# Feed-forward gate stage: the split of the gated product into its high and low parts becomes a scheduled event of its own

A Trainium2 kernel in raw Bass, reviewed for correctness before it was run.

## The reference

~~~python
import jax
import jax.numpy as jnp
from jax import lax
import numpy as np
D_MODEL = 2048
BATCH = 1
SEQ = 256
DEPTH = 2
CHUNK = 64
MEM_TOKENS = 256
EPS = 1e-6
NEG_INF = -1e30
GROUP_WIDTH = D_MODEL // 4
MIX_WIDTH = 4 * GROUP_WIDTH
MLA_HEADS = 4
MLA_NOPE = 128
MLA_ROPE = 64
MLA_V = GROUP_WIDTH // MLA_HEADS
MLA_Q_LORA = 384
MLA_KV_LORA = 128
ROPE_THETA = 10000.0
Q_BLOCK = 128
SGU_HEADS = 4
SGU_HEAD_DIM = GROUP_WIDTH // SGU_HEADS
SGU_BLOCK = 128
CONV_WIDTH = GROUP_WIDTH
CONV_K = 3
SWA_HEAD_DIM = 64
SWA_Q_HEADS = GROUP_WIDTH // SWA_HEAD_DIM
SWA_KV_HEADS = 2
SWA_WINDOW = 128
SWA_WINDOW_CHUNKS = SWA_WINDOW // CHUNK
T5_BUCKETS = 32
T5_MAX_DISTANCE = 128
X_HEADS = 4
X_HEAD_DIM = 128
X_WIDTH = X_HEADS * X_HEAD_DIM
FFN_DIM = 5632
FFN_CONV_K = 3
COLS_MLA = MLA_Q_LORA + MLA_KV_LORA + MLA_ROPE
COLS_SGU = 2 * GROUP_WIDTH
COLS_CONV = 3 * CONV_WIDTH
COLS_SWA = (SWA_Q_HEADS + 2 * SWA_KV_HEADS) * SWA_HEAD_DIM
IN_COLS = COLS_MLA + COLS_SGU + COLS_CONV + COLS_SWA
kernel_name = "chunk_causal_hybrid_head_group_trunk"
def rms_norm(x, g):
    xf = x.astype(jnp.float32)
    y = xf * lax.rsqrt(jnp.mean(xf * xf, axis=-1, keepdims=True) + EPS)
    return (y * g.astype(jnp.float32)).astype(x.dtype)
def layer_norm(x, g, b):
    xf = x.astype(jnp.float32)
    mu = jnp.mean(xf, axis=-1, keepdims=True)
    xc = xf - mu
    var = jnp.mean(xc * xc, axis=-1, keepdims=True)
    y = xc * lax.rsqrt(var + EPS) * g.astype(jnp.float32) + b.astype(jnp.float32)
    return y.astype(x.dtype)
def rope(x, positions):
    half = x.shape[-1] // 2
    inv_freq = ROPE_THETA ** (-jnp.arange(half, dtype=jnp.float32) / half)
    ang = positions.astype(jnp.float32)[:, :, None, None] * inv_freq
    cos, sin = jnp.cos(ang), jnp.sin(ang)
    xf = x.astype(jnp.float32)
    x1, x2 = xf[..., :half], xf[..., half:]
    return jnp.concatenate([x1 * cos - x2 * sin, x2 * cos + x1 * sin], axis=-1).astype(x.dtype)
def causal_dwconv(x, w):
    K = w.shape[0]
    S = x.shape[1]
    xp = jnp.pad(x, ((0, 0), (K - 1, 0), (0, 0)))
    y = w[K - 1] * x
    for k in range(K - 1):
        y = y + w[k] * xp[:, k:k + S]
    return y
def chunk_causal_attention(q, k, v, scale):
    B, S, H, Dk = q.shape
    Dv = v.shape[-1]
    nq = S // Q_BLOCK
    qb = q.reshape(B, nq, Q_BLOCK, H, Dk).transpose(1, 0, 2, 3, 4)
    key_chunk = jnp.arange(S) // CHUNK
    def one_block(args):
        qi, i = args
        s = jnp.einsum('bqhd,bkhd->bhqk', qi, k, preferred_element_type=jnp.float32) * scale
        q_chunk = (i * Q_BLOCK + jnp.arange(Q_BLOCK)) // CHUNK
        mask = key_chunk[None, :] <= q_chunk[:, None]
        s = jnp.where(mask[None, None], s, NEG_INF)
        p = jax.nn.softmax(s, axis=-1).astype(v.dtype)
        return jnp.einsum('bhqk,bkhd->bqhd', p, v)
    out = lax.map(one_block, (qb, jnp.arange(nq)))
    return out.transpose(1, 0, 2, 3, 4).reshape(B, S, H, Dv)
def mla_mixer(z, positions, q_norm, w_uq, kv_norm, w_ukv):
    B, S, _ = z.shape
    cq, ckv, kr = jnp.split(z, [MLA_Q_LORA, MLA_Q_LORA + MLA_KV_LORA], axis=-1)
    q = (rms_norm(cq, q_norm) @ w_uq).reshape(B, S, MLA_HEADS, MLA_NOPE + MLA_ROPE)
    kv = (rms_norm(ckv, kv_norm) @ w_ukv).reshape(B, S, MLA_HEADS, MLA_NOPE + MLA_V)
    q_nope, q_pe = jnp.split(q, [MLA_NOPE], axis=-1)
    k_nope, v = jnp.split(kv, [MLA_NOPE], axis=-1)
    q_pe = rope(q_pe, positions)
    k_pe = rope(kr[:, :, None, :], positions)
    q = jnp.concatenate([q_nope, q_pe], axis=-1)
    k = jnp.concatenate([k_nope, jnp.broadcast_to(k_pe, (B, S, MLA_HEADS, MLA_ROPE))], axis=-1)
    o = chunk_causal_attention(q, k, v, (MLA_NOPE + MLA_ROPE) ** -0.5)
    return o.reshape(B, S, MLA_HEADS * MLA_V)
def sgu_mixer(z, ln_g, ln_b, w_s, b_s):
    B, S, _ = z.shape
    u, v = jnp.split(jax.nn.gelu(z, approximate=False), 2, axis=-1)
    nb = S // SGU_BLOCK
    v = layer_norm(v.reshape(B, nb, SGU_BLOCK, SGU_HEADS, SGU_HEAD_DIM), ln_g, ln_b)
    pos_chunk = np.arange(SGU_BLOCK) // CHUNK
    mask = jnp.asarray(pos_chunk[None, :] <= pos_chunk[:, None])
    w = jnp.where(mask[None], w_s, 0)
    sv = jnp.einsum('hij,bnjhc->bnihc', w, v) + b_s.T[:, :, None]
    return u * sv.reshape(B, S, GROUP_WIDTH)
def conv_mixer(z, conv_w):
    b_gate, c_gate, val = jnp.split(z, 3, axis=-1)
    return b_gate * causal_dwconv(c_gate * val, conv_w)
def t5_bucket(rel):
    nb = T5_BUCKETS // 2
    max_exact = nb // 2
    n = np.abs(rel)
    large = max_exact + (np.log(np.maximum(n, 1) / max_exact) / np.log(T5_MAX_DISTANCE / max_exact)
                         * (nb - max_exact)).astype(np.int32)
    large = np.minimum(large, nb - 1)
    return (rel > 0).astype(np.int32) * nb + np.where(n < max_exact, n, large).astype(np.int32)
def t5_band_bias(table):
    band = SWA_WINDOW_CHUNKS * CHUNK
    rel = np.arange(band)[None, :] - (SWA_WINDOW_CHUNKS - 1) * CHUNK - np.arange(CHUNK)[:, None]
    bucket = jnp.asarray(t5_bucket(rel))
    return jnp.transpose(table[bucket], (2, 0, 1))
def swa_sink_mixer(z, sinks, bias):
    B, S, _ = z.shape
    nc = S // CHUNK
    W = SWA_WINDOW_CHUNKS
    G = SWA_Q_HEADS // SWA_KV_HEADS
    qd = SWA_Q_HEADS * SWA_HEAD_DIM
    kd = SWA_KV_HEADS * SWA_HEAD_DIM
    q, k, v = jnp.split(z, [qd, qd + kd], axis=-1)
    q = q.reshape(B, nc, CHUNK, SWA_KV_HEADS, G, SWA_HEAD_DIM)
    k = k.reshape(B, nc, CHUNK, SWA_KV_HEADS, SWA_HEAD_DIM)
    v = v.reshape(B, nc, CHUNK, SWA_KV_HEADS, SWA_HEAD_DIM)
    def band(t):
        tp = jnp.pad(t, ((0, 0), (W - 1, 0), (0, 0), (0, 0), (0, 0)))
        return jnp.concatenate([tp[:, s:s + nc] for s in range(W)], axis=2)
    kb, vb = band(k), band(v)
    s = jnp.einsum('bnqkgd,bnjkd->bnkgqj', q, kb, preferred_element_type=jnp.float32) * SWA_HEAD_DIM ** -0.5
    s = s + bias.reshape(SWA_KV_HEADS, G, CHUNK, W * CHUNK).astype(jnp.float32)
    key_chunk = np.arange(nc)[:, None] - (W - 1) + np.arange(W * CHUNK)[None, :] // CHUNK
    valid = jnp.asarray(key_chunk >= 0)
    s = jnp.where(valid[None, :, None, None, None, :], s, NEG_INF)
    sink = jnp.broadcast_to(sinks.astype(jnp.float32).reshape(SWA_KV_HEADS, G)[None, None, :, :, None, None],
                            s.shape[:-1] + (1,))
    p = jax.nn.softmax(jnp.concatenate([s, sink], axis=-1), axis=-1)[..., :-1]
    o = jnp.einsum('bnkgqj,bnjkd->bnqkgd', p.astype(vb.dtype), vb)
    return o.reshape(B, S, qd)
def memory_cross_attention(x, mem, g_x, g_m, w_q, w_kv, w_o):
    B, S, _ = x.shape
    M = mem.shape[1]
    q = (rms_norm(x, g_x) @ w_q).reshape(B, S, X_HEADS, X_HEAD_DIM)
    kv = (rms_norm(mem, g_m) @ w_kv).reshape(B, M, 2, X_HEADS, X_HEAD_DIM)
    k, v = kv[:, :, 0], kv[:, :, 1]
    s = jnp.einsum('bqhd,bkhd->bhqk', q, k, preferred_element_type=jnp.float32) * X_HEAD_DIM ** -0.5
    p = jax.nn.softmax(s, axis=-1).astype(v.dtype)
    o = jnp.einsum('bhqk,bkhd->bqhd', p, v).reshape(B, S, X_WIDTH)
    return o @ w_o
def conv_gated_ffn(x, g, w_up, conv_w, w_down):
    h = causal_dwconv(rms_norm(x, g) @ w_up, conv_w)
    gate, up = jnp.split(h, 2, axis=-1)
    return (jax.nn.silu(gate) * up) @ w_down
def setup_inputs(seed: int = 0) -> dict:
    key = jax.random.key(seed)
    k = jax.random.split(key, 27)
    f32 = jnp.float32
    L = DEPTH
    def nrm(kk, shape, scale):
        return jax.random.normal(kk, shape, f32) * scale
    def gain(kk, shape):
        return 1.0 + 0.05 * jax.random.normal(kk, shape, f32)
    x = nrm(k[0], (BATCH, SEQ, D_MODEL), 1.0)
    mem = nrm(k[1], (BATCH, MEM_TOKENS, D_MODEL), 1.0)
    offsets = jax.random.randint(k[2], (BATCH, 1), 0, 1024, dtype=jnp.int32)
    positions = offsets + jnp.arange(SEQ, dtype=jnp.int32)[None, :]
    return {
        "x": x,
        "mem": mem,
        "positions": positions,
        "attn_norm": gain(k[3], (L, D_MODEL)),
        "w_in": nrm(k[4], (L, D_MODEL, IN_COLS), D_MODEL ** -0.5),
        "mla_q_norm": gain(k[5], (L, MLA_Q_LORA)),
        "mla_w_uq": nrm(k[6], (L, MLA_Q_LORA, MLA_HEADS * (MLA_NOPE + MLA_ROPE)), MLA_Q_LORA ** -0.5),
        "mla_kv_norm": gain(k[7], (L, MLA_KV_LORA)),
        "mla_w_ukv": nrm(k[8], (L, MLA_KV_LORA, MLA_HEADS * (MLA_NOPE + MLA_V)), MLA_KV_LORA ** -0.5),
        "sgu_ln_g": gain(k[9], (L, SGU_HEADS, SGU_HEAD_DIM)),
        "sgu_ln_b": nrm(k[10], (L, SGU_HEADS, SGU_HEAD_DIM), 0.02),
        "sgu_w_s": nrm(k[11], (L, SGU_HEADS, SGU_BLOCK, SGU_BLOCK), SGU_BLOCK ** -0.5),
        "sgu_b_s": 1.0 + nrm(k[12], (L, SGU_HEADS, SGU_BLOCK), 0.1),
        "conv_w": nrm(k[13], (L, CONV_K, CONV_WIDTH), CONV_K ** -0.5),
        "swa_sinks": nrm(k[14], (L, SWA_Q_HEADS), 0.5),
        "rel_bias_table": nrm(k[15], (T5_BUCKETS, SWA_Q_HEADS), 0.3),
        "w_out": nrm(k[16], (L, MIX_WIDTH, D_MODEL), MIX_WIDTH ** -0.5),
        "cross_norm": gain(k[17], (L, D_MODEL)),
        "mem_norm": gain(k[18], (L, D_MODEL)),
        "w_cq": nrm(k[19], (L, D_MODEL, X_WIDTH), D_MODEL ** -0.5),
        "w_ckv": nrm(k[20], (L, D_MODEL, 2 * X_WIDTH), D_MODEL ** -0.5),
        "w_co": nrm(k[21], (L, X_WIDTH, D_MODEL), X_WIDTH ** -0.5),
        "ffn_norm": gain(k[22], (L, D_MODEL)),
        "w_up": nrm(k[23], (L, D_MODEL, 2 * FFN_DIM), D_MODEL ** -0.5),
        "ffn_conv_w": nrm(k[24], (L, FFN_CONV_K, 2 * FFN_DIM), FFN_CONV_K ** -0.5),
        "w_down": nrm(k[25], (L, FFN_DIM, D_MODEL), FFN_DIM ** -0.5),
        "final_norm": gain(k[26], (D_MODEL,)),
    }
def reference(x, mem, positions, attn_norm, w_in, mla_q_norm, mla_w_uq, mla_kv_norm, mla_w_ukv,
              sgu_ln_g, sgu_ln_b, sgu_w_s, sgu_b_s, conv_w, swa_sinks, rel_bias_table, w_out,
              cross_norm, mem_norm, w_cq, w_ckv, w_co, ffn_norm, w_up, ffn_conv_w, w_down, final_norm):
    rel_bias = t5_band_bias(rel_bias_table)
    splits = [COLS_MLA, COLS_MLA + COLS_SGU, COLS_MLA + COLS_SGU + COLS_CONV]
    for l in range(DEPTH):
        z = rms_norm(x, attn_norm[l]) @ w_in[l]
        z_mla, z_sgu, z_conv, z_swa = jnp.split(z, splits, axis=-1)
        mixed = jnp.concatenate([
            mla_mixer(z_mla, positions, mla_q_norm[l], mla_w_uq[l], mla_kv_norm[l], mla_w_ukv[l]),
            sgu_mixer(z_sgu, sgu_ln_g[l], sgu_ln_b[l], sgu_w_s[l], sgu_b_s[l]),
            conv_mixer(z_conv, conv_w[l]),
            swa_sink_mixer(z_swa, swa_sinks[l], rel_bias),
        ], axis=-1)
        x = x + mixed @ w_out[l]
        x = x + memory_cross_attention(x, mem, cross_norm[l], mem_norm[l], w_cq[l], w_ckv[l], w_co[l])
        x = x + conv_gated_ffn(x, ffn_norm[l], w_up[l], ffn_conv_w[l], w_down[l])
    return rms_norm(x, final_norm)
_drawn_inputs = setup_inputs
def setup_inputs(seed=0):
    import zlib
    import numpy as np
    out = dict(_drawn_inputs(seed))
    spreads = {}
    factors = {'mla_q_norm': 8.0,
     'mla_kv_norm': 7.124,
     'sgu_ln_g': 3.11,
     'sgu_ln_b': 7.801,
     'swa_sinks': 8.0,
     'cross_norm': 8.0,
     'mem_norm': 5.749}
    for name, (base, spread) in spreads.items():
        noise = np.random.default_rng([zlib.crc32(name.encode()), seed]).standard_normal(out[name].shape)
        drawn = base * np.exp(spread * noise) if base else spread * noise
        out[name] = jnp.asarray(drawn.astype(out[name].dtype))
    for name, factor in factors.items():
        out[name] = (out[name] * factor).astype(out[name].dtype)
    return out
~~~

## The kernel before

This version passed the check below.

Parts that the change does not touch are left out, as marked.

~~~python
from contextlib import ExitStack
import numpy as np
import concourse.bass as bass
from concourse import mybir
F32 = mybir.dt.float32
F32R = mybir.dt.float32r
BF16 = mybir.dt.bfloat16
I32 = mybir.dt.int32
ACT = mybir.ActivationFunctionType
ALU = mybir.AluOpType
AX_X = mybir.AxisListType.X
P = 128
D, S, DEPTH, CHUNK, MEM = 2048, 256, 2, 64, 256
GROUP = D // 4
Q_LORA, KV_LORA, ROPE, NOPE = 384, 128, 64, 128
FFN = 5632
EPS, NEG = 1e-6, -1e30
BUCKETS, MAX_DISTANCE, SWA_HEADS = 32, 128, 8
KD = D // P
KF = FFN // P
BLOCKS = S // P
MLA_SCALE = float((NOPE + ROPE) ** -0.5)
SWA_SCALE = float(64 ** -0.5)
X_SCALE = float(128 ** -0.5)
TPC = 8
CW = TPC * P
RING = 4
LEAD = 3
X_PARTS = 4
BANKS = 4
# ... lines 31 to 39 left out
def stream():
# ... lines 41 to 53 left out
    cross += [Job("cross_o", i, "mixed", 4) for i in range(KD)]
    up = [Job("up", i, "h", KD) for i in range(2 * KF)]
    down = [Job("down", i, "hidden", KF) for i in range(KD)]
    return mixers, out, cross, up, down
class Chunk:
    def __init__(self, c, pos):
# ... lines 60 to 64 left out
def chunked(jobs, c0, tiles0, ragged=False):
    chunks, tiles = [], tiles0
    for job in jobs:
        for t in range(job.tiles):
            if not chunks or chunks[-1].tiles == TPC or (ragged and t == 0):
                chunks.append(Chunk(c0 + len(chunks), c0 + len(chunks)))
                chunks[-1].tiles_before = tiles
# ... lines 72 to 74 left out
def plan():
    mixers, out, cross, up, down = stream()
    sections, c, tiles = [], 0, 0
    for name, jobs, body, ragged in (("mixers", mixers, None, False), ("w_out", out, 4, False),
                                     ("cross", cross, None, False), ("up_first", up[:4], None, False),
                                     ("up", up[4:], 4, False), ("down", down, 4, True)):
        turns = 1 if body is None else len(jobs) // body
        chunks, after = chunked(jobs[: len(jobs) // turns], c, tiles, ragged)
        sections.append((name, chunks, turns))
        c += len(chunks) * turns
        tiles += (after - tiles) * turns
    byc = {ch.c: ch for _, chunks, _ in sections for ch in chunks}
    end_of = {job.key: ch.c for _, chunks, _ in sections for ch in chunks for job, t in ch.parts}
    def at(c, *event):
        byc[c].extras.append(event)
    at(0, "stat", "x")
    first = end_of["swa_v", 0] + 2
    for s in range(8 + 3):
        at(first + 2 * s - s // 4, "attend", "swa", s)
    at(end_of["key_rope", 1] + 1, "stat", "cq")
    at(end_of["key_rope", 1] + 2, "stat", "ckv")
    first = end_of["sgu_v", 0] + 1
    for step in range(4):
        at(first + step, "sgu_norm", step)
    for i in range(4):
        at(max(first + 5 + 2 * i, end_of["sgu_u", i] + 1), "sgu_mix", i)
    first = end_of["mla_v", 0] + 1
    for s in range(4 + 3):
        at(first + 2 * s, "attend", "mla", s)
    memory = end_of["mem_k", 0] - 1
    at(memory - 10, "mem_squares")
    for n in range(4):
        at(memory - 4 + n, "mem_split", 4 * n)
    at(memory, "stat", "mem")
    at(end_of["cross_q", 0] - 1, "stat", "x2")
    first = end_of["cross_q", 3] + 1
    for s, c_s in enumerate((0, 1, 2, 4, 5, 7, 7)):
        at(first + c_s, "attend", "cross", s)
    at(end_of["up", 0] - 1, "stat", "x3")
    for i in range(7):
        at(end_of["up", i] + 1, "ffn_conv", i)
        at(end_of["up", i] + 2, "ffn_gate", i)
    slot = 0
    for name, chunks, turns in sections:
        start = slot
        for ch in chunks:
            for job, t in ch.parts:
                if t == job.tiles - 1:
                    job.slot = slot
                    slot += 2 if job.wide else 1
            for e in ch.extras:
                if e[0] == "stat":
                    byc[ch.c].extras[byc[ch.c].extras.index(e)] = (*e, slot)
                    slot += 1
        if turns > 1:
            assert (slot - start) % BANKS == 0 and len(chunks) % RING == 0
            slot = start + (slot - start) * turns
    assert c % RING == 0
    return sections, c, tiles, slot
SECTIONS, CHUNKS, TILES, SLOTS = plan()
FFN_TAIL = [("ffn_conv", 2 * KF - 1), ("ffn_gate", 2 * KF - 1)]
SLOT_PAD = -SLOTS % BANKS
UNITS = {"swa": 8, "mla": 4, "cross": 4}
class Here:
    def __init__(self):
        self.phase, self.layer, self.turn, self.loop = "before", 0, 0, None
class Signal:
    def __init__(self, sem, name, book, here):
        self.sem, self.name, self.here = sem, name, here
        self.old, self.new = book.get(name, {}), {}
        self.count = self.entry = 0
    def tick(self, *key):
        self.count += 1
        key = ("at", self.here.phase, self.here.loop, key)
        assert key not in self.new, (self.name, key)
        self.new[key] = self.count
        return self.sem, 1
    def value(self, count, loop):
        h, before, layer = self.here, self.old.get("before", 0), self.old.get("layer", 0)
        if h.phase == "before":
            return count
        if h.phase == "after":
            return before + DEPTH * layer + count
        v = h.layer * layer + (before + count)
        return v + h.turn * self.old.get(("turn", loop), 0) if loop else v
    def at(self, *key, straight=False, back=False):
        loop = None if straight else self.here.loop
        count = self.named(loop, key)
        return self.sem, self.value(count - (self.old.get(("turn", loop), 0) if back else 0), loop)
    def at_last_turn(self, loop, *key):
        return self.sem, self.value(self.named(loop, key) + self.old.get(("more turns", loop), 0), None)
    def named(self, loop, key):
        key = ("at", self.here.phase, loop, key)
        count = self.new.get(key) or self.old.get(key)
        assert count or not self.old, (self.name, key)
        return count or 1
    def last(self):
        return self.sem, self.value(self.count, self.here.loop)
    def before_layer(self, less=0):
        return self.sem, self.value(-less if self.old else 0, None)
# ... lines 175 to 178 left out
    def leave(self, loop, turns):
        if self.count != self.entry:
            self.new["turn", loop] = self.count - self.entry
            self.count = self.entry + (self.count - self.entry) * turns
            self.new["end", loop] = self.count
            self.new["more turns", loop] = self.new["turn", loop] * (turns - 1)
    def phase_ends(self, phase):
        if self.count:
            self.new[phase] = self.count
        self.count = 0
def write_program(nc, book, xT_d, memT_d, pos_d, w_attn_d, w_up_d, w_down_d, small_d, sgu_d, table_d,
# ... lines 190 to 192 left out
    with ExitStack() as ctx:
# ... lines 194 to 204 left out
        hidden_base = top[0]
        hidden = place("hidden", [P, KF, 2, S], F32R)
        hidden_end = top[0]
        ident = place("ident", [P, P])
# ... lines 209 to 218 left out
        padded = place("padded", [P, 2, 2 + S])
        tapped = place("tapped", [P, 2, S])
        small = place("small", [P, small_d.shape[2]])
        tiny = place("tiny", [P, 64])
# ... lines 223 to 256 left out
        G_CQ, G_CKV, G_CROSS, G_FFN, G_NEXT, G_MEM = 0, 3, 4, 20, 36, 52
        SINKS, CONV_W, FFN_W = 68, 76, 88
        MAX, BIAS, SUM, SINK, BN, RSTD = 0, 4, 8, 12, 16, 56
        bank = [ctx.enter_context(nc.psum_tensor(f"bank{i}", [P, 2, S], F32)) for i in range(BANKS)]
        scores = [ctx.enter_context(nc.psum_tensor(f"scores{i}", [P, 2, 2 * P], F32)) for i in range(2)]
        turned = ctx.enter_context(nc.psum_tensor("turned", [P, 4, P], F32))
        heads_out = ctx.enter_context(nc.psum_tensor("heads_out", [P, 4, P], F32))
        bias_banks = [t[:, :, :].rearrange("p a s -> p (a s)") for t in (*scores, turned)]
        def signal(name):
            s = Signal(ctx.enter_context(nc.semaphore(name)), name, book, here)
            signals.append(s)
            return s
        sem = lambda name: ctx.enter_context(nc.semaphore(name))
# ... lines 270 to 272 left out
        LO_CREDIT, BANK_CREDIT, TILE_CREDIT = RING, BANKS, 1
# ... lines 274 to 277 left out
        stat_summed, scored, probs_turned, heads_summed, sgu_mixed, bias_laid = map(
            signal, ("stat_summed", "scored", "probs_turned", "heads_summed", "sgu_mixed", "bias_laid"))
        half_copied, rooted, exped, turned_copied, part_hi, gelued, tapped_last, roped = map(
            signal, ("half_copied", "rooted", "exped", "turned_copied", "part_hi", "gelued", "tapped_last", "roped"))
        added, scaled, stat_ready, softmax, part_lo, sgu_ready, convolved, setup = map(
            signal, ("added", "scaled", "stat_ready", "softmax", "part_lo", "sgu_ready", "convolved", "setup"))
        squared, tile_squared = map(signal, ("squared", "tile_squared"))
        block = ctx.enter_context(nc.Block())
# ... lines 286 to 288 left out
        def chunk_no(ch, body):
            v = here.layer * CHUNKS + ch.c
            return v + here.turn * body if here.loop else v
        def sections(eng, visit, extra):
            for name, chunks, turns in SECTIONS:
                if turns == 1:
                    for ch in chunks:
                        visit(ch, 0)
                    continue
                with eng.Fori(0, turns) as turn:
                    here.loop, here.turn = name, turn
                    for s in signals:
                        s.enter()
                    for ch in chunks:
                        visit(ch, len(chunks))
                for s in signals:
                    s.leave(name, turns)
                here.loop, here.turn = None, 0
                if name == "up":
                    for event in FFN_TAIL:
                        extra(*event)
        def program(eng, before, visit, after, extra=lambda *event: None, layer_end=lambda: None):
# ... lines 311 to 326 left out
        def tiles_at(count):
            v = here.layer * TILES + count + TILE_CREDIT
            return v + here.turn * tiles_in_body[here.loop] if here.loop else v
        def tiles_to(job, ch):
            last = max(n for n, (j, t) in enumerate(ch.parts) if j is job)
# ... lines 332 to 334 left out
        def slot_count(slot, body_jobs):
            v = here.layer * (SLOTS + SLOT_PAD) + slot
            return v + here.turn * body_jobs if here.loop else v
        def index(job):
            return here.turn * 4 + job.i if here.loop else job.i
        def up_tick(signal, what, i):
            if here.loop and i < 4:
                return signal.at(what, i + 4, back=True)
            if not here.loop and i >= 4:
                return signal.at_last_turn("up", what, i % 4 + 4)
            return signal.at(what, i)
        tiles_in = {}
# ... lines 347 to 396 left out
        def _(pe):
# ... lines 398 to 407 left out
            def source_ready(job, t, ch):
# ... lines 409 to 411 left out
                if kind == "swa_qk":
                    pe.wait_ge(*part_lo.before_layer(KD - 1 - t))
                elif kind == "mla_q" and t == 0:
                    pe.wait_ge(*part_lo.at("latent", 2))
                elif kind == "mla_k":
                    pe.wait_ge(*part_lo.at("latent", 3))
                elif kind == "mem_k" and t % 4 == 0:
                    pe.wait_ge(*part_lo.at("mem", t + 3))
                elif kind == "w_out" and t == 0:
                    for key in (("swa", 7), ("mla", 3), ("sgu", 3), ("conv", 3)):
                        pe.wait_ge(*part_lo.at(*key, straight=True))
                elif kind == "cross_q" and t >= KD - 2:
                    pe.wait_ge(*part_lo.loop_end("w_out", KD - 1 - t))
                elif kind == "cross_q" and t == 0:
                    pe.wait_ge(*part_lo.loop_end("w_out", 2))
                elif kind == "cross_o" and t % 2 == 0:
                    pe.wait_ge(*part_lo.at("cross", t + 1))
                elif kind == "up" and t >= KD - 4:
                    pe.wait_ge(*part_lo.at("cross_o", t))
                elif kind == "up" and t == 0:
                    pe.wait_ge(*part_lo.at("cross_o", KD - 5))
                elif kind == "down" and t == 0:
                    pe.wait_ge(*part_lo.loop_end("up"))
                elif kind == "down" and t == KF - 1:
                    pe.wait_ge(*part_lo.at("up", 2 * KF - 1, straight=True))
            def run(ch, body):
                slot = ch.pos % RING
# ... lines 439 to 473 left out
                for event in ch.extras:
                    extra(*event)
            def extra(kind, *args):
                if kind == "stat":
                    which, slot = args
                    src = squares[which.rstrip("23")]
                    pe.wait_ge(*{"x": squared.before_layer, "x2": lambda: squared.loop_end("w_out"),
# ... lines 481 to 489 left out
                elif kind == "attend":
                    attend(*args)
                elif kind == "sgu_mix":
                    i, = args
                    pe.wait_ge(*sgu_ready.at("v"))
                    pe.wait_ge(*(part_lo.at("sgu", i - 1) if i else part_lo.at("swa", 7)))
# ... lines 496 to 501 left out
            def attend(kind, s):
# ... lines 503 to 535 left out
                if s >= 3:
# ... lines 537 to 542 left out
                    elif kind == "mla":
                        pe.wait_ge(*part_lo.at("sgu", 3))
                    if kind == "cross" and b == 0:
                        pe.wait_ge(*scaled.at("mem_v", i))
                    for e in range(2):
# ... lines 548 to 564 left out
        def _(act):
            def split_hi(ch, body):
                c = ch.c + LEAD
                slot, cols = c % RING, width(c)
                landed = here.layer * (CHUNKS // RING * 16) + (c // RING + 1) * 16
                act.wait_ge(raw_landed[slot], landed + here.turn * (body // RING * 16) if here.loop else landed)
                act.wait_ge(tiles_done, tiles_at(ch.tiles_before))
                act.activation(w_hi[:, slot, 0:cols], raw[:, slot, 0:cols], ACT.Copy).then_inc(hi_made, 1)
            def before():
                act.wait_ge(gain_landed, 16)
                for n in range(X_PARTS):
                    act.wait_ge(x_landed[n], 16)
                    for m in range(n * KD // X_PARTS, (n + 1) * KD // X_PARTS):
                        act.activation(h[:, m, 0, :], xT[:, m, :], ACT.Copy,
                                       scale=small[:, G_NEXT + m:G_NEXT + m + 1]).then_inc(*part_hi.tick("x", m))
                    if n < LEAD:
                        act.wait_ge(raw_landed[n], 16)
                        act.activation(w_hi[:, n, :], raw[:, n, :], ACT.Copy).then_inc(hi_made, 1)
                for i in range(2):
                    act.wait_ge(*setup.at("angle", i))
# ... lines 585 to 591 left out
            def copy_half(job, ch):
                act.wait_ge(tiles_done, tiles_to(job, ch))
                act.activation(half[:, job.slot % BANKS, :], bank[job.slot % BANKS][:, 1, :], ACT.Copy).then_inc(
                    *half_copied.tick(*job.key))
            def evacuate(job, ch):
                kind, i = job.kind, job.i
                if not job.wide and not job.short:
                    copy_half(job, ch)
                if kind in ("w_out", "cross_o", "down"):
                    m = index(job)
                    gain = {"w_out": G_CROSS, "cross_o": G_FFN, "down": G_NEXT}[kind]
                    act.wait_ge(*scaled.at(kind, i))
                    act.activation(h[:, m, 0, :], xT[:, m, :], ACT.Copy,
                                   scale=col(small, gain, m)).then_inc(
                        *part_hi.tick(kind, i))
                elif kind == "latent":
                    dst, g = (cq[:, i, 0, :], G_CQ + i) if i < 3 else (ckv[:, 0, 0, :], G_CKV)
                    if i == 0:
                        act.wait_ge(param_landed, here.layer * 32 + 32)
                    act.wait_ge(*scaled.at(kind, i))
                    act.activation(dst, padded[:, i % 2, 2:], ACT.Copy, scale=small[:, g:g + 1]).then_inc(
                        *part_hi.tick(kind, i))
                elif kind == "sgu_v":
                    for b in range(BLOCKS):
                        act.wait_ge(*scaled.at(kind, 0))
                        act.activation(sgu_v[:, b, :], sgu_v[:, b, :], ACT.Gelu).then_inc(*gelued.tick("v", b))
                elif kind == "sgu_u":
                    act.wait_ge(*scaled.at(kind, i))
                    act.activation(sgu_u[:, i, :], sgu_u[:, i, :], ACT.Gelu).then_inc(*gelued.tick("u", i))
                elif kind == "conv":
                    if i % 3 == 1:
                        act.wait_ge(*scaled.at(kind, i))
                        act.activation(tapped[:, 0, :], padded[:, 0, 2:], ACT.Copy,
                                       scale=small[:, CONV_W + 3 * (i // 3) + 2:CONV_W + 3 * (i // 3) + 3]).then_inc(
                            *tapped_last.tick(kind, i))
                    if i % 3 == 2:
                        act.wait_ge(*convolved.at("out", i // 3))
                        act.activation(mixed[:, 8 + i // 3, 0, :], tapped[:, 1, :], ACT.Copy).then_inc(
                            *part_hi.tick("conv", i // 3))
            def extra(kind, *args):
                if kind == "stat":
                    which = args[0]
                    r = rms[which.rstrip("23")]
                    act.wait_ge(*stat_ready.at(which))
                    act.activation(r[:, :], r[:, :], ACT.Sqrt).then_inc(*rooted.tick(which))
                elif kind == "ffn_conv":
                    i, = args
                    act.wait_ge(*up_tick(scaled, "up", i))
                    act.activation(tapped[:, i % 2, :], padded[:, i % 2, 2:], ACT.Copy,
                                   scale=col(small, FFN_W, (here.turn * 4 + i) * 3 + 2)).then_inc(
                        *tapped_last.tick("up", i))
                elif kind == "ffn_gate":
                    i, = args
                    if i % 2 == 0:
                        act.wait_ge(*convolved.at("up", i))
                        act.activation(tapped[:, 0, :], tapped[:, 0, :], ACT.Silu).then_inc(*gelued.tick("gate", i))
                    else:
                        act.wait_ge(*convolved.at("gated", i))
                        act.activation(hidden[:, here.turn * 2 + i // 2, 0, :], tapped[:, 1, :], ACT.Copy).then_inc(
                            *part_hi.tick("up", i))
                elif kind == "attend":
                    attend(*args)
                elif kind == "sgu_norm":
                    if args[0] != 1:
                        return
                    act.wait_ge(*sgu_ready.at("var"))
                    act.activation(tiny[:, RSTD:RSTD + 8], tiny[:, RSTD:RSTD + 8], ACT.Sqrt).then_inc(*rooted.tick("sgu"))
                elif kind == "sgu_mix":
                    i, = args
                    act.wait_ge(*sgu_ready.at("out", i))
                    act.activation(mixed[:, 4 + i, 0, :], tapped[:, 1, :], ACT.Copy).then_inc(*part_hi.tick("sgu", i))
                elif kind == "mem_split":
                    m0, = args
                    act.wait_ge(mem_landed, here.layer * 16 + 16)
                    for m in range(m0, m0 + 4):
                        act.activation(mem[:, m, 0, :], mem_raw[:, m, 1, :], ACT.Copy,
                                       scale=small[:, G_MEM + m:G_MEM + m + 1]).then_inc(*part_hi.tick("mem", m))
            def attend(kind, s):
                if s < UNITS[kind]:
                    scale = {"swa": 1.0, "mla": MLA_SCALE, "cross": X_SCALE}[kind]
                    b = s % 2
                    keys = S if kind == "cross" else P * (b + 1)
                    col0 = 2 * (s % 2)
                    act.wait_ge(*softmax.at(kind, s, "bias"))
                    for e in range(2):
                        src = scores[s % 2][:, e, 0:keys] if kind == "cross" else probs[:, s % 2, e, 0:keys]
                        ins = act.activation(probs[:, s % 2, e, 0:keys], src, ACT.Exp,
                                             bias=tiny[:, BIAS + col0 + e:BIAS + col0 + e + 1], scale=scale,
                                             accum_out=tiny[:, SUM + col0 + e:SUM + col0 + e + 1])
                        if kind == "swa" or e == 1:
                            ins.then_inc(*exped.tick(kind, s, e))
                    if kind == "swa":
                        act.activation(tiny[:, SINK + col0:SINK + col0 + 2], tiny[:, SINK + col0:SINK + col0 + 2],
                                       ACT.Exp).then_inc(*exped.tick(kind, s, 2))
                if 2 <= s < UNITS[kind] + 2:
                    u = s - 2
                    kb = 2 if kind == "cross" else u % 2 + 1
                    act.wait_ge(*probs_turned.at(kind, u))
                    act.activation(probs_t[:, u % 2, 0:2 * kb, :], turned[:, 0:2 * kb, :], ACT.Copy).then_inc(
                        *turned_copied.tick(kind, u))
                if s >= 3:
# ... lines 693 to 698 left out
                    else:
                        dst, src = mixed[:, 2 * i:2 * i + 2, 0, frames], heads_out[:, 0:2, :]
                    act.activation(dst, src, ACT.Copy).then_inc(*part_hi.tick(kind, u))
            def after():
                act.wait_ge(*stat_ready.at("x_end"))
# ... lines 704 to 706 left out
        def _(dve):
# ... lines 708 to 711 left out
            ROUND = float(1.5 * 2 ** 23)
# ... lines 713 to 717 left out
            def before():
# ... lines 719 to 733 left out
                for n in range(X_PARTS):
                    dve.wait_ge(x_landed[n], 16)
                    for m in range(n * KD // X_PARTS, (n + 1) * KD // X_PARTS):
                        dve.wait_ge(*part_hi.at("x", m))
                        dve.scalar_tensor_tensor(out=h[:, m, 1, :], in0=xT[:, m, :], scalar=small[:, G_NEXT + m:G_NEXT + m + 1],
                                                 in1=h[:, m, 0, :].bitcast(F32), op0=ALU.mult, op1=ALU.subtract).then_inc(
# ... lines 740 to 793 left out
            def evacuate(job, ch):
# ... lines 795 to 819 left out
                if kind in ("w_out", "cross_o", "down"):
                    m = index(job)
                    gain = {"w_out": G_CROSS, "cross_o": G_FFN, "down": G_NEXT}[kind]
                    dve.tensor_tensor(xT[:, m, :], xT[:, m, :], t, ALU.add).then_inc(*scaled.tick(kind, i))
                    dve.wait_ge(*part_hi.at(kind, i))
                    if job.short:
                        dve.sem_inc(bank_freed, 1)
# ... lines 827 to 843 left out
                elif kind == "latent":
# ... lines 845 to 850 left out
                    dst, g = (cq[:, i], G_CQ + i) if i < 3 else (ckv[:, 0], G_CKV)
                    dve.wait_ge(*part_hi.at(kind, i))
                    dve.scalar_tensor_tensor(out=dst[:, 1, :], in0=z, scalar=small[:, g:g + 1],
                                             in1=dst[:, 0, :].bitcast(F32), op0=ALU.mult,
# ... lines 855 to 888 left out
                elif kind == "conv":
# ... lines 890 to 892 left out
                    elif part == 1:
                        times_r(padded[:, 1, 2:], "x").then_inc(*scaled.tick("value", i))
                        dve.wait_ge(*scaled.at("value", i))
                        dve.tensor_tensor(padded[:, 0, 2:], padded[:, 0, 2:], padded[:, 1, 2:], ALU.mult).then_inc(
                            *scaled.tick(kind, i))
                        taps(kind, i, tapped[:, 0, :], padded[:, 0], CONV_W + 3 * tile)
                    else:
                        times_r(padded[:, 1, 2:], "x").then_inc(*scaled.tick(kind, i))
                        dve.wait_ge(*scaled.at(kind, i))
                        if tile:
                            dve.wait_ge(*part_hi.at("conv", tile - 1))
                        dve.tensor_tensor(tapped[:, 1, :], padded[:, 1, 2:], tapped[:, 0, :], ALU.mult).then_inc(
                            *convolved.tick("out", tile))
                        lo_of(mixed[:, 8 + tile], tapped[:, 1, :], "conv", tile)
                elif kind == "up":
                    times_r(padded[:, i % 2, 2:], "x3").then_inc(*scaled.tick(kind, i))
            def lo_of(dst, src, *key):
                dve.wait_ge(*part_hi.at(*key))
                dve.tensor_tensor(dst[:, 1, :], src, dst[:, 0, :].bitcast(F32), ALU.subtract).then_inc(*part_lo.tick(*key))
            def taps(kind, i, out, frames, base, m=0):
                dve.wait_ge(*tapped_last.at(kind, i))
                dve.scalar_tensor_tensor(out=out, in0=frames[:, 1:1 + S], scalar=col(small, base + 1, m), in1=out,
                                         op0=ALU.mult, op1=ALU.add).then_inc(*convolved.tick("tap", kind, i))
                dve.wait_ge(*convolved.at("tap", kind, i))
                dve.scalar_tensor_tensor(out=out, in0=frames[:, 0:S], scalar=col(small, base, m), in1=out,
                                         op0=ALU.mult, op1=ALU.add).then_inc(*convolved.tick(kind, i))
                dve.wait_ge(*convolved.at(kind, i))
            def extra(kind, *args):
                if kind == "stat":
                    which, slot = args
                    r = rms[which.rstrip("23")]
                    src = bank[slot % BANKS][:, :, :].rearrange("p a s -> p (a s)")
                    dim = {"cq": Q_LORA, "ckv": KV_LORA}.get(which, D)
                    dve.wait_ge(*stat_summed.at(which))
                    dve.tensor_scalar(r[:, :], src[:, 0:S + BLOCKS], 1.0 / dim, EPS, ALU.mult, ALU.add).then_inc(
                        bank_freed, 1)
                    dve.wait_ge(bank_freed, slot_count(slot, 0) + 1 + BANK_CREDIT)
                    dve.reciprocal(r[:, :], r[:, :]).then_inc(*stat_ready.tick(which))
                    if which in ("x", "cq"):
                        dve.wait_ge(*rooted.at(which))
                        for n in range(2):
                            dve.tensor_tensor(rope_r[:, n, :], rope[:, n, :], r[:, 0:S], ALU.mult).then_inc(
                                *stat_ready.tick("rope", which, n))
                        dve.wait_ge(*stat_ready.last())
                elif kind == "ffn_conv":
                    i, = args
                    taps("up", i, tapped[:, i % 2, :], padded[:, i % 2], FFN_W, (here.turn * 4 + i) * 3)
                elif kind == "ffn_gate":
                    i, = args
                    if i % 2:
                        dve.wait_ge(*up_tick(gelued, "gate", i - 1))
                        dve.tensor_tensor(tapped[:, 1, :], tapped[:, 1, :], tapped[:, 0, :], ALU.mult).then_inc(
                            *convolved.tick("gated", i))
                        lo_of(hidden[:, here.turn * 2 + i // 2], tapped[:, 1, :], "up", i)
                elif kind == "attend":
                    attend(*args)
                elif kind == "sgu_norm":
                    step, = args
                    if step < 2:
                        b = step
                        dve.wait_ge(*gelued.at("v", b))
                        for n in range(4 * b, 4 * b + 4):
                            v = sgu_v[:, b, (n % 4) * P:(n % 4 + 1) * P]
                            dve.bn_stats(tiny[:, BN + 16:BN + 22], v).then_inc(*sgu_ready.tick("stats", n))
                            wait_apart(dve, *sgu_ready.at("stats", n))
                            dve.bn_aggr(tiny[:, BN + 2 * n:BN + 2 * n + 2], tiny[:, BN + 16:BN + 22]).then_inc(
                                *sgu_ready.tick("aggr", n))
                            dve.wait_ge(*sgu_ready.at("aggr", n))
                    if step == 1:
                        var = tiny[:, BN:BN + 16].rearrange("p (n t) -> p n t", t=2)[:, :, 1]
                        dve.tensor_scalar(tiny[:, RSTD:RSTD + 8], var, EPS, None, ALU.add).then_inc(*sgu_ready.tick("eps"))
                        dve.wait_ge(*sgu_ready.at("eps"))
                        dve.reciprocal(tiny[:, RSTD:RSTD + 8], tiny[:, RSTD:RSTD + 8]).then_inc(*sgu_ready.tick("var"))
                    if step == 2:
                        dve.wait_ge(*rooted.at("sgu"))
                        for n in range(8):
                            b, i = divmod(n, 4)
                            v = sgu_v[:, b, i * P:(i + 1) * P]
                            dve.tensor_scalar(v, v, tiny[:, BN + 2 * n:BN + 2 * n + 1], tiny[:, RSTD + n:RSTD + n + 1],
                                              ALU.subtract, ALU.mult).then_inc(*sgu_ready.tick("normed", n))
                    if step == 3:
                        dve.wait_ge(*sgu_ready.at("normed", 7))
                        for b in range(BLOCKS):
                            dve.tensor_tensor(sgu_v[:, b, :], sgu_v[:, b, :], sgu_par[:, 1, :], ALU.mult).then_inc(
                                *sgu_ready.tick("gain", b))
                        dve.wait_ge(*sgu_ready.at("gain", 1))
                        for b in range(BLOCKS):
                            ins = dve.tensor_tensor(sgu_v[:, b, :], sgu_v[:, b, :], sgu_par[:, 2, :], ALU.add)
                        ins.then_inc(*sgu_ready.tick("v"))
                elif kind == "sgu_mix":
                    i, = args
                    dve.wait_ge(*sgu_mixed.at(i))
                    if i:
                        dve.wait_ge(*part_hi.at("sgu", i - 1))
                    for b in range(BLOCKS):
                        ins = dve.tensor_tensor(tapped[:, 1, b * P:(b + 1) * P], heads_out[:, b, :],
                                                sgu_par[:, 3, i * P:(i + 1) * P], ALU.add)
                    ins.then_inc(*sgu_ready.tick("biased", i))
                    dve.wait_ge(*gelued.at("u", i))
                    dve.wait_ge(*sgu_ready.at("biased", i))
                    dve.tensor_tensor(tapped[:, 1, :], tapped[:, 1, :], sgu_u[:, i, :], ALU.mult).then_inc(
                        *sgu_ready.tick("out", i))
                    lo_of(mixed[:, 4 + i], tapped[:, 1, :], "sgu", i)
                elif kind == "mem_split":
                    m0, = args
                    dve.wait_ge(*squared.at("mem", m0 + 3))
                    for m in range(m0, m0 + 4):
                        dve.wait_ge(*part_hi.at("mem", m))
                        dve.scalar_tensor_tensor(out=mem[:, m, 1, :], in0=mem_raw[:, m, 1, :],
                                                 scalar=small[:, G_MEM + m:G_MEM + m + 1],
                                                 in1=mem[:, m, 0, :].bitcast(F32), op0=ALU.mult,
                                                 op1=ALU.subtract).then_inc(*part_lo.tick("mem", m))
            def attend(kind, s):
# ... lines 1006 to 1050 left out
                if s >= 3:
                    u = s - 3
                    i, b = u // 2, u % 2
                    frames = slice(b * P, (b + 1) * P)
                    dve.wait_ge(*part_hi.at(kind, u))
                    if kind == "swa":
                        m, src = mixed[:, 12 + i, :, frames], heads_out[:, 0, :]
# ... lines 1058 to 1076 left out
        def _(pool):
# ... lines 1078 to 1093 left out
            def visit(ch, body):
                for job in ended(ch):
# ... lines 1096 to 1099 left out
                    elif kind == "latent":
                        pool.wait_ge(*scaled.at(kind, i))
                        add_square(padded[:, i % 2, 2:], squares["cq" if i < 3 else "ckv"], kind, i)
                for kind, *args in ch.extras:
                    if kind == "stat":
                        acc = squares[args[0].rstrip("23")]
                        wait_apart(pool, *stat_summed.at(args[0]))
                        pool.memset(acc[:, :], 0.0).then_inc(*tile_squared.tick("zero", args[0]))
                    elif kind == "mem_squares":
                        pool.wait_ge(mem_landed, here.layer * 16 + 16)
# ... lines 1110 to 1140 left out
def lay_out(x, mem, positions, attn_norm, w_in, mla_q_norm, mla_w_uq, mla_kv_norm, mla_w_ukv, sgu_ln_g, sgu_ln_b,
# ... lines 1142 to 1155 left out
    for l in range(DEPTH):
# ... lines 1157 to 1178 left out
        attn.append(t.reshape(t.shape[0], P, CW))
        u = w_up[l].reshape(KD, P, 2, KF, P).transpose(3, 2, 0, 1, 4).reshape(-1, TPC, P, P).transpose(0, 2, 1, 3)
        ups.append(u.reshape(u.shape[0], P, CW))
        downs.append(w_down[l].reshape(KF, P, KD, P).transpose(2, 1, 0, 3).reshape(KD, P, KF * P))
# ... lines 1183 to 1206 left out
def kernel(**inputs):
# ... lines 1208 to 1210 left out
    def write(book):
        nc = bacc.Bacc("TRN2", target_bir_lowering=False, num_devices=1, dynamic_dma_scratch_size=1024)
        args = [nc.dram_tensor(n, a.shape, mybir.dt.from_np(a.dtype), kind="ExternalInput").ap()
                for n, a in arrays.items()]
        out = nc.dram_tensor("outT", (P, KD, S), F32, kind="ExternalOutput").ap()
# ... lines 1216 to 1221 left out
~~~

## The change

The odd `ffn_gate` event used to do the multiply on the Vector engine and at once the hand-off that writes both halves of `hidden`, so the Scalar engine stopped in that chunk until the multiply was done. The change moves the Scalar copy and the Vector subtraction into a new event, `ffn_out`, one chunk later. The Scalar engine can then go on with the next weight split while the Vector engine multiplies. The last feed-forward pair gets its `ffn_out` in `FFN_TAIL`.

~~~diff
--- before.py
+++ after.py
@@ -113,8 +113,10 @@
     at(end_of["up", 0] - 1, "stat", "x3")
     for i in range(7):
         at(end_of["up", i] + 1, "ffn_conv", i)
         at(end_of["up", i] + 2, "ffn_gate", i)
+        if i % 2 and end_of["up", i] + 3 <= end_of["up", 7]:
+            at(end_of["up", i] + 3, "ffn_out", i)
     slot = 0
     for name, chunks, turns in sections:
         start = slot
         for ch in chunks:
@@ -131,9 +133,9 @@
             slot = start + (slot - start) * turns
     assert c % RING == 0
     return sections, c, tiles, slot
 SECTIONS, CHUNKS, TILES, SLOTS = plan()
-FFN_TAIL = [("ffn_conv", 2 * KF - 1), ("ffn_gate", 2 * KF - 1)]
+FFN_TAIL = [("ffn_conv", 2 * KF - 1), ("ffn_gate", 2 * KF - 1), ("ffn_out", 2 * KF - 1)]
 SLOT_PAD = -SLOTS % BANKS
 UNITS = {"swa": 8, "mla": 4, "cross": 4}
 class Here:
     def __init__(self):
@@ -644,12 +646,13 @@
                     i, = args
                     if i % 2 == 0:
                         act.wait_ge(*convolved.at("up", i))
                         act.activation(tapped[:, 0, :], tapped[:, 0, :], ACT.Silu).then_inc(*gelued.tick("gate", i))
-                    else:
-                        act.wait_ge(*convolved.at("gated", i))
-                        act.activation(hidden[:, here.turn * 2 + i // 2, 0, :], tapped[:, 1, :], ACT.Copy).then_inc(
-                            *part_hi.tick("up", i))
+                elif kind == "ffn_out":
+                    i, = args
+                    act.wait_ge(*convolved.at("gated", i))
+                    act.activation(hidden[:, here.turn * 2 + i // 2, 0, :], tapped[:, 1, :], ACT.Copy).then_inc(
+                        *part_hi.tick("up", i))
                 elif kind == "attend":
                     attend(*args)
                 elif kind == "sgu_norm":
                     if args[0] != 1:
@@ -942,9 +945,11 @@
                     if i % 2:
                         dve.wait_ge(*up_tick(gelued, "gate", i - 1))
                         dve.tensor_tensor(tapped[:, 1, :], tapped[:, 1, :], tapped[:, 0, :], ALU.mult).then_inc(
                             *convolved.tick("gated", i))
-                        lo_of(hidden[:, here.turn * 2 + i // 2], tapped[:, 1, :], "up", i)
+                elif kind == "ffn_out":
+                    i, = args
+                    lo_of(hidden[:, here.turn * 2 + i // 2], tapped[:, 1, :], "up", i)
                 elif kind == "attend":
                     attend(*args)
                 elif kind == "sgu_norm":
                     step, = args
~~~

## The check

The check is the build for the chip, then a run in the instruction-level simulator with its race detector on. The run must end, and the outputs must be finite and agree with the reference within bounds. The ways it can end:

A. it passes
B. a data race: two accesses to the same memory (SBUF, PSUM or DRAM) that nothing orders, a PSUM bank conflict among them
C. a semaphore race: a wait that different increments can meet, or an increment or clear that is not ordered with a wait and can change what the wait sees
D. deadlock or hang: instructions wait on each other for ever, whether the build finds the cycle, the simulator stops, or the run times out
E. NaN or inf turns up in an output or on the way
F. wrong values: finite, but they differ from the reference by more than the check allows
G. a read of memory that was never written or still holds another tile's data, or an access out of bounds
H. the build refuses the kernel: no space, an operand or instruction that the hardware rules do not allow, or a check of the builder such as low-precision accumulation
I. the chip stops the program with an error

## The review, before the run

**Where the events land.** Each up job is 16 tiles, or two chunks. With c0 the first up chunk, `end_of["up", i]` is c0+2i+1 for i = 0..7. `up_first` is c0..c0+7 and the loop body is c0+8..c0+15. `ffn_out` for i = 1, 3, 5 falls at c0+6, c0+10 and c0+14. All are at most c0+15, so the new condition drops none of them. Job 7 of the last turn is job 87, which `FFN_TAIL` handles.

**Coverage of `hidden`.** The index is `here.turn * 2 + i // 2`. Event 1 writes pair 0. Over 21 turns, events 3 and 5 write 2t+1 and 2t+2, which are pairs 1..42. The tail writes pair 43. All 44 pairs are written once.

**`tapped[:, 0, :]`, the place that deserves the least trust.** The Vector engine reads it in the gated multiply of event i (chunk c0+2i+3). The Scalar engine overwrites it in `ffn_conv` i+1 (chunk c0+2i+4). The guard was the `gated` wait in the odd `ffn_gate`, and that wait has moved into the same chunk as the overwrite. List order decides safety. Iteration i appends `ffn_out` i before iteration i+1 appends `ffn_conv` i+1, so chunks 6, 10 and 14 hold `[ffn_out i, ffn_conv i+1]`. The Scalar engine still passes `act.wait_ge(*convolved.at("gated", i))` before it writes.

**`tapped[:, 1, :]`.** It is now read one chunk later by the Scalar copy and by `lo_of`.
- The next Scalar write is `ffn_conv` i+2 at chunk c0+2i+6, behind `up_tick(scaled, "up", i)`.
- That tick comes from the `times_r` of job i+2, evacuated at c0+2i+5, after `lo_of` at c0+2i+4 in Vector order.
- Across turns, `lo_of` 5 is at chunk 14 and the `times_r` of job 7 at chunk 15. The next turn's `ffn_conv` 3 waits for that tick through `back=True`. The tail waits for it through `at_last_turn`.
- Between `lo_of` and that `times_r` the Vector engine still runs `taps`, as before.
- `lo_of` reads the gated product behind `part_hi`, which follows the `gated` wait. This is the same chain as before.

**`padded`.** The reuse is ordered by `tapped_last` inside `taps`, which is untouched.

**Semaphore counts.**
- `gated` 3 ticks at chunk 9 and is awaited at chunk 10. `gated` 5 ticks at 13 and is awaited at 14. Neither crosses a turn, so the keys match with loop "up". Event 1 and the tail have no loop on both sides.
- `part_hi` and `part_lo` still tick twice per turn in the same order, so turn and end counts are unchanged.
- `convolved` and `gelued` keep their tick order.
- No key is ticked twice, so the assert in `tick` holds.

**Consumer.** PE's `down` waits `part_lo.loop_end("up")` at tile 0. That count includes `ffn_out` 5 of the last turn, so pairs 0..42 are ready. Tile 43 waits `part_lo.at("up", 2 * KF - 1, straight=True)`, which is ticked in the tail with no loop. Both still mean the right bytes.

**Deadlock.** In chunk 6 the Vector engine waits for the Scalar copy, and that copy waits for a multiply the Vector engine issued in chunk 5. The Scalar work ahead of it is the split for chunk 9, which needs that chunk's weights landed (`raw_landed`) and the tiles before chunk 6. Bank evacuation happens at odd chunks, so none falls in the chunk of a new event. In the tail, conv, gate and out run in that order on both engines.

**Other engines.** The visible branches of PE and Pool ignore unknown event names. Some of that code is not shown, as is the order of evacuation and extras inside a visit. Either order keeps the argument above.

**Buffers sharing the `hidden` region.** Its first write moves later, which cannot bring it closer to earlier users.

**Shapes, dtypes, numerics.** The instructions and operands are identical. Only their place in the stream moves. There are no new tensors and no new PSUM accesses.

Chances: A 94, B 2, C 1, D 1, E 0.3, F 1, G 0.3, H 0.3, I 0.1.

Forecast: A

## The result

The version passed the check.

## Which parts matter

Each of these was run through the same check:

- the change without its part at lines 117 to 117 (from `slot = 0`) of the kernel before: failed with a data race ("RaceCondition: Single-core race (core 0) / READ(tapped_71) without proper synchronization with prior op WRITE(tapped_71) which is Activation instruction #367, but this READ is only synchronized with Activation instructions through #365. / Prior Instruction I-7083 : ACT Activation wait:S[scaled]>=R[Activation_tmp_7080] out=[dt.float32@tapped_71_set:[[512, 128], [1, 256]]] in=[dt.float32@padded_70_set+2:[[516, 128], [1, 256]], 0, dt.float32@small_72_set+96:[[352, 128], [1, 1]], 0] func=ActivationFunctionType.Copy  update:S[tapped_last]++1")
- the change without its part at lines 135 to 135 (from `FFN_TAIL = [("ffn_conv", 2 * KF - 1), ("ffn_gate", 2 * KF - 1)]`) of the kernel before: was refused by the build ("AssertionError: ('part_lo', ('at', 'layer', None, ('up', 87))) /   line 448, in run: source_ready(job, t, ch) /   line 438, in source_ready: pe.wait_ge(*part_lo.at("up", 2 * KF - 1, straight=True))")
- the change without its part at lines 648 to 651 (from `else:`) of the kernel before: passed the check

## Why

The riskiest place is `tapped[:, 0, :]`. The Vector engine reads it in the gated product of an odd job i, at chunk c0+2i+3, where c0 is the first `up` chunk. The Scalar engine overwrites it in `ffn_conv` i+1, at chunk c0+2i+4.

Before the change, the Scalar engine waited for `gated` in the odd `ffn_gate`, one chunk before the overwrite. Now `act.wait_ge(*convolved.at("gated", i))` stands in `ffn_out`, in the same chunk as the overwrite. It comes first only because `plan()` appends `ffn_out` i in iteration i and `ffn_conv` i+1 in iteration i+1, and `for event in ch.extras:` walks a list (that line is printed for the Tensor engine; the Scalar engine's own walk is in the lines left out). In chunks c0+6, c0+10 and c0+14 the wait therefore precedes the write.

The run without the scheduling lines shows that the wait is needed; it does not test the order within the list. With no `ffn_out` event before the tail, the Scalar engine meets no `gated` wait there, and the detector reported a race on `tapped_71`. The prior write it names is a Copy from `padded_70_set+2` with its scale at `small_72_set+96`. Since `FFN_W` is 88, and 88 + 2·3 + 2 = 96, this is `ffn_conv` 2, whose chunk c0+6 is where `ffn_out` 1 belongs.

The message does not name the reader. The gated product of job 1 is the one that fits. The `taps` of job 2 also touch that half, but they wait on `tapped_last`, which this same write ticks. Swapping the two appends, or placing `ffn_out` one chunk later, would also put the overwrite ahead of the wait (not run).

`tapped[:, 1, :]` is now read one chunk later, by the Scalar copy and by `lo_of`, at c0+2i+4. The next Scalar write, `ffn_conv` i+2, sits behind `act.wait_ge(*up_tick(scaled, "up", i))`. That tick comes from the `times_r` of job i+2, at c0+2i+5, after `lo_of` in Vector order. Across turns, `ffn_out` 5 is at c0+14 and the `times_r` of job 7 at c0+15, and the next turn reaches that tick through `back=True`.

The Vector engine's own read of the product is also ordered by semaphore. `lo_of` waits on `part_hi`, and the Scalar copy that ticks it waits on `gated`.

Coverage of `hidden` is complete. Event 1 writes pair 0, events 3 and 5 write pairs 2t+1 and 2t+2 over 21 turns, and the tail writes pair 43. The condition `end_of["up", i] + 3 <= end_of["up", 7]` keeps all three events, since the latest is c0+14 against c0+15.

The tail entry is needed. Without it, `part_lo` never gets the key `('up', 87)`, and the build stopped at PE's wait with `straight=True`.

Each `ffn_out` in the loop lies in the same turn as its `gated` tick, so the plain `at("gated", i)` names the right count. Had an `ffn_out` moved into the next turn, it would have needed `up_tick`, as the gate wait does (not run).

The run that kept the Scalar copy in `ffn_gate` passed. The Vector half of the move therefore passes the check by itself, without the Scalar half. An earlier `part_hi` tick still satisfies the later `lo_of`.

Three things stay open. No run moved only the Scalar half, which would leave the Vector engine waiting on `part_hi` a chunk before the copy that ticks it. The first failing run also dropped the writes of pairs 0 to 42, so it shows only the first fault found. No run shows a time saved.

## On a chip

No run above measures time, so whether the Scalar engine gains anything on a chip rests on nothing shown. The reuse of `tapped[:, 1, :]` relies on the `times_r` tick implying that the earlier `lo_of` has finished reading; the Trainium skill, "TensorE: Matmul & The Clock Gate", gives the Vector queue as strict FIFO, which supports the order but does not measure this case.

## The review in hindsight

The forecast was right. The deciding step was naming `tapped[:, 0, :]` as the place of least trust and closing it with "Iteration i appends `ffn_out` i before iteration i+1 appends `ffn_conv` i+1, so chunks 6, 10 and 14 hold `[ffn_out i, ffn_conv i+1]`."

The run without the scheduling lines raced on that tensor, and the write it names, `ffn_conv` 2, is the one the review's argument protects. The review's remark that tile 43 waits on a key "which is ticked in the tail with no loop" matches the other failing run, where the missing tail entry left that key undefined at build time.

The coverage count of 44 pairs and the check that each `gated` tick and wait share a turn also hold. No real flaw shows in the steps that carried the forecast.

## What to carry to other kernels

When a wait is moved later in one engine's stream, look for later writes that it was also protecting, not only the instruction it stands in front of. Here the wait ahead of a copy from one half of a buffer also guarded the other half, and taking its event away gave a race at the next overwrite. When work becomes an event of its own, check that every place which ran the old work, the loop tail included, now schedules the new event, because a waiter may name a tick that no longer exists.
